# A change to a kernel

A Trainium2 kernel in Tile for eight cores. Each change is traced through the code before it is run; then its result is given, and at the end why.

## The inputs

From the reference program:

~~~python
D_MODEL = 2048
BATCH = 1
SEQ = 256
DEPTH = 2
N_MEM = 256
NUM_MIXERS = 2
N_A = (DEPTH + 1) // 2
N_B = DEPTH // 2
MIX_WIDTH = (3 * D_MODEL) // 4
XA_HEADS = 4
XA_WIDTH = D_MODEL - MIX_WIDTH
XA_DIM = XA_WIDTH // XA_HEADS
HGRN_HEAD_DIM = 128
HGRN_HEADS = MIX_WIDTH // HGRN_HEAD_DIM
GLA_HEADS = 4
GLA_KEY_WIDTH = MIX_WIDTH // 2
GLA_DK = GLA_KEY_WIDTH // GLA_HEADS
GLA_DV = MIX_WIDTH // GLA_HEADS
GLA_GATE_RANK = 16
GLA_GATE_NORMALIZER = 16.0
CHUNK = 64
D_FF = ((8 * D_MODEL // 3 + 255) // 256) * 256
EPS = 1e-6
HGRN_IN = 4 * MIX_WIDTH + XA_WIDTH
GLA_IN = 2 * GLA_KEY_WIDTH + 2 * MIX_WIDTH + GLA_GATE_RANK + XA_WIDTH
kernel_name = "hgrn2_gla_interleaved_memxattn_trunk"
_drawn_inputs = setup_float32
def setup_float32(seed: int = 0) -> dict:
    key = jax.random.key(0)
    ks = jax.random.split(key, 20)
    f32 = jnp.float32
    def nrm(k, shape, scale):
        return jax.random.normal(k, shape, f32) * scale
    def gain(k, shape):
        return 1.0 + 0.02 * jax.random.normal(k, shape, f32)
    return {
        "x": jax.random.normal(ks[0], (BATCH, SEQ, D_MODEL), f32),
        "mem": jax.random.normal(ks[1], (BATCH, N_MEM, D_MODEL), f32),
        "norm_mix": gain(ks[2], (DEPTH, D_MODEL)),
        "norm_ffn": gain(ks[3], (DEPTH, D_MODEL)),
        "norm_mem": gain(ks[4], (D_MODEL,)),
        "norm_final": gain(ks[5], (D_MODEL,)),
        "hgrn_w_in": nrm(ks[6], (N_A, D_MODEL, HGRN_IN), D_MODEL ** -0.5),
        "hgrn_lb_logits": nrm(ks[7], (N_A, MIX_WIDTH), 0.5),
        "hgrn_onorm": gain(ks[8], (N_A, HGRN_HEAD_DIM)),
        "gla_w_in": nrm(ks[9], (N_B, D_MODEL, GLA_IN), D_MODEL ** -0.5),
        "gla_w_gk": nrm(ks[10], (N_B, GLA_GATE_RANK, GLA_KEY_WIDTH), GLA_GATE_RANK ** -0.5),
        "gla_b_gk": nrm(ks[11], (N_B, GLA_KEY_WIDTH), 0.01),
        "gla_onorm": gain(ks[12], (N_B, GLA_DV)),
        "w_mem_kv": nrm(ks[13], (DEPTH, D_MODEL, 2 * XA_WIDTH), D_MODEL ** -0.5),
        "w_out": nrm(ks[14], (DEPTH, D_MODEL, D_MODEL), D_MODEL ** -0.5),
        "w_gate_up": nrm(ks[15], (DEPTH, D_MODEL, 2 * D_FF), D_MODEL ** -0.5),
        "w_down": nrm(ks[16], (DEPTH, D_FF, D_MODEL), D_FF ** -0.5),
    }
def setup_float32(seed=0):
    import zlib
    import numpy as np
    out = dict(_drawn_inputs(seed))
    spreads = {}
    factors = {'norm_ffn': 2.727,
     'norm_mem': 8.0,
     'norm_final': 7.528,
     'hgrn_onorm': 4.132,
     'gla_b_gk': 25.355,
     'gla_onorm': 40.937}
    for name, (base, spread) in spreads.items():
        noise = np.random.default_rng([zlib.crc32(name.encode()), seed]).standard_normal(out[name].shape)
        drawn = base * np.exp(spread * noise) if base else spread * noise
        out[name] = __import__('jax').numpy.asarray(drawn.astype(out[name].dtype))
    for name, factor in factors.items():
        out[name] = (out[name] * factor).astype(out[name].dtype)
    return out
def setup_inputs():
    return {k: jnp.asarray(v).astype(jnp.bfloat16) for k, v in setup_float32(0).items()}
~~~

## The kernel

This version passes the check below. Parts that the changes do not touch are left out, as marked.

~~~python
import concourse.bass as bass
from concourse import mybir
from concourse.masks import make_identity
BF = mybir.dt.bfloat16
F32 = mybir.dt.float32
ALU = mybir.AluOpType
AF = mybir.ActivationFunctionType
AX = mybir.AxisListType.X
D = 2048
T = 128
KT = 16
MIXW = 1536
FF = 704
EPS = 1e-6
ALL = [list(range(8))]
INFLIGHT = 1000 * 1024
class Sched:
    def __init__(self):
        self.clock, self.ev, self.th = 0, {}, []
    def fire(self, name, delay=0):
        self.ev[name] = self.clock + delay
    def spawn(self, prio, gen):
        self.th.append([prio, len(self.th), gen, self.clock, None])
    def run(self):
        while self.th:
            best, soon = None, None
            for t in self.th:
                if t[4] is not None:
                    if t[4] not in self.ev:
                        continue
                    t[3], t[4] = max(t[3], self.ev[t[4]]), None
                if t[3] <= self.clock and (best is None or t[:2] < best[:2]):
                    best = t
# ... lines 34 to 53 left out
def input_shard_spec():
    return {}
def kernel(tc, ins, outs):
    nc = tc.nc
    out = outs[0]
    pid = nc.sync.partition_id()
    head = nc.sync.snap(pid // 2)
# ... lines 61 to 63 left out
    with ExitStack() as es:
        cst = es.enter_context(tc.tile_pool(name="cst", bufs=1))
        wp = es.enter_context(tc.tile_pool(name="wp", bufs=1))
        rp = es.enter_context(tc.tile_pool(name="rp", bufs=1))
        ap_ = es.enter_context(tc.tile_pool(name="act", bufs=1))
        pmm = es.enter_context(tc.tile_pool(name="pmm", bufs=5, space=bass.MemoryType.PSUM))
        psm = es.enter_context(tc.tile_pool(name="psm", bufs=3, space=bass.MemoryType.PSUM))
        wdmas = []
        def wdma(o, i):
            n = 2
            for d in o.shape:
                n *= d
            ins_ = nc.sync.dma_start(out=o, in_=i)
            wdmas.append((ins_, n))
            tot = 0
            for d, z in reversed(wdmas):
                tot += z
                if tot > INFLIGHT and d is not ins_:
                    tc.add_manual_dep(ins_.ins, d.ins.name,
                                      mybir.DependencyInfo(mybir.DependencyClass.Sync, mybir.DependencyReason.DATA),
                                      reason="bounded prefetch queue")
                    break
            return ins_
        def act_t(shape, dt, tag, bufs=1):
            return ap_.tile(shape, dt, name=tag, tag=tag, bufs=bufs)
        def mmt(shape, name):
            return pmm.tile(shape, F32, name=name, tag="mm")
        def smt(shape, name, dt=F32):
            return psm.tile(shape, dt, name=name, tag="sm")
        mm = nc.tensor.matmul
        V, A = nc.vector, nc.scalar
        def bc(ap, axis, n):
            u = ap.unsqueeze(axis)
            s = list(u.shape)
            s[axis] = n
            return u.to_broadcast(s)
        nc.scalar.preload_act_table_set("natural_log_exp_and_others")
        xh = []
        for h in range(2):
            t = wp.tile([128, D], BF, name=f"x{h}", tag=f"gu{h}")
            wdma(t[:], ins["x"][0, h * T:(h + 1) * T, :])
            xh.append(t)
        vec = cst.tile([48, 128], BF, name="vec")
        nc.gpsimd.memset(vec[:], 0.0)
        rows = lambda ap: ap.rearrange("(r c) -> r c", c=128)
        wdma(vec[0:16, :], rows(ins["norm_mix"][0, :]))
        wdma(vec[16:32, :], rows(ins["norm_mem"][:]))
        own = bass.ds(pid * 256, 256)
        wdma(vec[32:34, :], rows(ins["norm_ffn"][0, own]))
        wdma(vec[34:36, :], rows(ins["norm_mix"][1, own]))
        wdma(vec[36:38, :], rows(ins["norm_ffn"][1, own]))
        wdma(vec[38:40, :], rows(ins["norm_final"][own]))
        wdma(vec[40:41, :], ins["hgrn_onorm"][0:1, :])
        wdma(vec[41:43, 0:96], ins["gla_b_gk"][0, bass.ds(head * 192, 192)].rearrange("(r c) -> r c", c=96))
        par_s = pid % 2
        wdma(vec[43:44, :], ins["gla_onorm"][0:1, bass.ds(par_s * 192, 128)])
        wdma(vec[44:45, 0:64], ins["gla_onorm"][0:1, bass.ds(par_s * 192 + 128, 64)])
        xo = cst.tile([128, 2, 256], BF, name="xo")
        wdma(xo[:], ins["x"][0, :, own].rearrange("(h p) c -> p h c", p=128))
        idf = cst.tile([128, 128], F32, name="idf")
        make_identity(nc, idf[:])
        idb = cst.tile([128, 128], BF, name="idb")
        V.tensor_copy(idb[:], idf[:])
        onf = cst.tile([128, 128], F32, name="onf")
        nc.gpsimd.memset(onf[:], 1.0)
        onb = cst.tile([128, 128], BF, name="onb")
        nc.gpsimd.memset(onb[:], 1.0)
        epst = cst.tile([128, 1], F32, name="epst")
        nc.gpsimd.memset(epst[:], EPS)
        one1 = cst.tile([128, 1], F32, name="one1")
        nc.gpsimd.memset(one1[:], 1.0)
        msk = cst.tile([128, 128], F32, name="msk")
        nc.gpsimd.memset(msk[:], 1.0)
        nc.gpsimd.affine_select(out=msk[:], in_=msk[:], compare_op=ALU.is_ge, fill=0.0, base=0,
                                pattern=[[1, 128]], channel_multiplier=-1)
        w0 = {}
        def load_win(key, tag, col, width, src, splits=2):
            parts = []
            n = KT // splits
            for s in range(splits):
                t = wp.tile([128, n, width], BF, name=f"{key}_{s}", tag=tag[s] if isinstance(tag, tuple) else f"{tag}_{s}")
                m = min(n, 2048 // width)
                for q in range(0, n, m):
                    q1 = min(q + m, n)
                    wdma(t[:, q:q1], src[(s * n + q) * 128:(s * n + q1) * 128, col].rearrange("(k p) c -> p k c", p=128))
                parts.append(t)
            f = lambda k, lo, hi: parts[k // n][:, k % n, lo:hi]
            f.parts = parts
            return f
        hin = ins["hgrn_w_in"][0]
        c0 = nc.sync.snap(pid * 128 + head * 128)
        for nm, off in (("f", MIXW), ("q", 0), ("i", 2 * MIXW), ("g", 3 * MIXW)):
            w0[nm] = load_win("w0" + nm, "win" + nm, bass.ds(c0 + off, 256), 256, hin)
        w0["x"] = load_win("w0x", "winx", bass.ds(head * 128 + 4 * MIXW, 128), 128, hin)
        pv_ = smt([128, 48], "pvec", BF)
        nc.tensor.transpose(pv_[:], vec[:], idb[0:48, 0:48])
        vc = cst.tile([128, 48], F32, name="vc")
        V.tensor_copy(vc[:], pv_[:])
        def rs_from_tok(ss_tok, tag, bufs=2):
            lt = act_t([128, 1], F32, tag + "l")
            A.activation(lt[:], ss_tok, AF.Ln, bias=epst[:], scale=1.0 / D)
            rt = act_t([128, 1], F32, tag + "r", bufs)
            A.activation(rt[:], lt[:], AF.Exp, scale=-0.5)
            dg = act_t([128, 128], F32, "dg", 2)
            V.tensor_scalar_mul(dg[:], idf[:], rt[:])
            yield "w", 900
            pb = smt([128, 128], "prs")
            mm(pb[:], lhsT=onf[:], rhs=dg[:], start=True, stop=True)
            rb = act_t([128, 128], F32, tag + "b", bufs)
            V.tensor_copy(rb[:], pb[:])
            yield "p", 230
            return rt, rb
        def gain_T(src, col, hi, lo, tag):
            for g in range(2):
                ps = mmt([128, 512], "pT").bitcast(BF).rearrange("p (k t) -> p k t", t=T)
                for k in range(8):
                    nc.tensor.transpose(ps[:, k, :], src[:, (g * 8 + k) * 128:(g * 8 + k + 1) * 128], idb[:])
                tf = act_t([128, 8, T], F32, "asrc", 2)
                ks = slice(g * 8, g * 8 + 8)
                gb = bc(vc[:, col + g * 8:col + g * 8 + 8], 2, T)
                V.tensor_tensor(hi[:, ks, :], ps, gb, ALU.mult)
                V.tensor_tensor(tf[:], ps, gb, ALU.mult)
                nc.gpsimd.tensor_tensor(lo[:, ks, :], tf[:], hi[:, ks, :], ALU.subtract)
                yield "p", 500
        S = Sched()
        xT, xL, rt0, rb0, hres = [None] * 2, [None] * 2, [None] * 2, [None] * 2, [None] * 2
        def xprep(h):
            ss = act_t([128, 1], F32, f"ssx{h}")
            xT[h] = wp.tile([128, KT, T], BF, name=f"xT{h}", tag=f"dn{h}")
            xL[h] = tl = wp.tile([128, KT, T], BF, name=f"xL{h}", tag=f"wo{h}")
            A.activation(tl[:].rearrange("p k t -> p (k t)"), xh[h][:], AF.Square, accum_out=ss[:])
            yield from gain_T(xh[h], 0, xT[h], tl, "x")
            S.fire(f"xT{h}", 1500)
            rt0[h], rb0[h] = yield from rs_from_tok(ss[:], f"rs{h}")
            S.fire(f"rs0{h}")
            ps = smt([128, 512], "pho").bitcast(BF)[:, 0:256].rearrange("p (a t) -> p a t", t=T)
            for a in range(2):
                nc.tensor.transpose(ps[:, a, :], xo[:, h, a * 128:(a + 1) * 128], idb[:])
            hr = act_t([128, 2, T], F32, f"h{h}", 2)
            V.tensor_copy(hr[:], ps)
            hres[h] = hr
            yield "p", 200
        P_, Q_, X_ = [], [], []
        for h in range(2):
            P_.append(rp.tile([128, 8, 2, T], BF, name=f"P{h}"))
            Q_.append(rp.tile([128, 8, 258], BF, name=f"Q{h}"))
            X_.append(rp.tile([128, 8, T], BF, name=f"X{h}"))
            nc.gpsimd.memset(X_[h][64:128], 0.0)
        cc = es.enter_context(tc.collective(replica_groups=ALL, sems=18,
                                            shared_outs=[t[:] for t in P_ + Q_] + [t[0:64] for t in X_]))
        sems = list(cc.sems)
        def send(dst, src, repeat=None, rearrange=None):
            s = sems.pop(0)
            inc = cc.remote_dma_broadcast_einops(dst, src, remote_sem=s, repeat=repeat, rearrange=rearrange)
            return s, inc, dst
        def recv(tk):
            cc.wait_inc(tk[0], tk[1], acquire=[tk[2]])
        memT = [None]
        def load_mem():
            ts = []
            for m in range(2):
                t = wp.tile([128, D], BF, name=f"mem{m}", tag=f"gu{2 + m}")
                wdma(t[:], ins["mem"][0, m * 128:(m + 1) * 128, :])
                ts.append(t)
            hi = [wp.tile([128, KT, 128], BF, name=f"memT{m}", tag=f"dn{2 + m}") for m in range(2)]
            lo = [wp.tile([128, KT, 128], BF, name=f"memL{m}", tag=f"gu{4 + m}") for m in range(2)]
            return ts, hi, lo
        def mem_prep(tiles, mT):
            ts, hi, lo = tiles
            for m in range(2):
                ss = act_t([128, 1], F32, f"ssm{m}")
                A.activation(lo[m][:].rearrange("p k t -> p (k t)"), ts[m][:], AF.Square, accum_out=ss[:])
                yield from gain_T(ts[m], 16, hi[m], lo[m], "m")
                r, b = yield from rs_from_tok(ss[:], f"rm{m}", 1)
                mT.append((hi[m], lo[m], r, b))
                S.fire(f"mem{m}", 1500)
        def load_kv(l):
            kv = ins["w_mem_kv"][l]
            wk = load_win(f"wk{l}", "wk" if l == 0 else ("gu6",), bass.ds(head * 128, 128), 128, kv,
                          splits=2 - l)
            wv = load_win(f"wv{l}", "wv" if l == 0 else ("gu7",), bass.ds(pid * 64 + 512, 64), 64, kv, splits=1)
            return wk, wv
# ... lines 246 to 251 left out
        def kv_proj(l, w, mT):
            wk, wv = w
            for m in range(2):
                yield "e", f"mem{m}"
                hi, lo, rt, rb = mT[m]
                kp = mmt([128, 128], f"kp{l}")
                for k in range(KT):
                    mm(kp[:], lhsT=wk(k, 0, 128), rhs=hi[:, k, :], start=k == 0, stop=False)
                    mm(kp[:], lhsT=wk(k, 0, 128), rhs=lo[:, k, :], start=False, stop=k == KT - 1)
                    if k % 4 == 3:
                        yield "p", 480
                V.tensor_tensor(KTs[l][:, m * 128:m * 128 + 128], kp[:], rb[:], ALU.mult)
                vp = mmt([128, 64], f"vp{l}")
                for k in range(KT):
                    mm(vp[:], lhsT=hi[:, k, :], rhs=wv(k, 0, 64), start=k == 0, stop=k == KT - 1)
                    if k % 8 == 7:
                        yield "p", 350
                A.activation(Vts[l][:, m, 64 * l:64 * l + 64], vp[:], AF.Copy, scale=rt[:])
            S.fire(f"kv{l}", 300)
        def xatt(l, h, xq_ps, rt, dst):
# ... lines 272 to 296 left out
            PT = act_t([128, 2, T], BF, "xPT", 2)
# ... lines 298 to 305 left out
        def decay_k(c, kk, np_, ne, nsub, scl):
            L = T // nsub
            r = c[:].rearrange("p e (i s) -> p e i s", s=L)[:, :, :, L // 2 - 1]
            ks = act_t([np_, ne, nsub, T], BF, "gks")
            for e in range(ne):
                dk = act_t([np_, nsub, T], F32, "gdk")
                for i in range(nsub):
                    V.tensor_scalar(dk[:, i], c[:, e], r[:, e, i:i + 1], 60.0 / scl, ALU.subtract, ALU.min)
                A.activation(dk[:], dk[:], AF.Exp, scale=scl)
                V.tensor_tensor(ks[:, e], dk[:], bc(kk[:, e], 1, nsub), ALU.mult)
            return ks
        def decay_q(c, np_, ne, nsub, scl):
            L = T // nsub
            r = c[:].rearrange("p e (i s) -> p e i s", s=L)[:, :, :, L // 2 - 1]
            dq = act_t([np_, ne, T], F32, "gdq")
            V.tensor_tensor(dq[:].rearrange("p e (i s) -> p e i s", s=L),
                            c[:].rearrange("p e (i s) -> p e i s", s=L), bc(r, 3, L), ALU.subtract)
            A.activation(dq[:], dq[:], AF.Exp, scale=-scl)
            return dq
        def decay_state_k(c, kk, np_, ne, scl, tagp):
            ncl = act_t([np_, ne], F32, tagp + "ncl")
            V.tensor_scalar_mul(ncl[:], c[:, :, T - 1], -scl)
            ed = act_t([np_, ne, T], F32, tagp + "ed")
            for e in range(ne):
                A.activation(ed[:, e], c[:, e], AF.Exp, scale=scl, bias=ncl[:, e:e + 1])
            kd = act_t([np_, ne, T], BF, tagp + "kd")
            V.tensor_tensor(kd[:], ed[:], kk[:], ALU.mult)
            return kd
        def decay_inter_q(c, qs, np_, ne, scl, tagp):
            ei = act_t([np_, ne, T], F32, tagp + "ed")
            A.activation(ei[:], c[:], AF.Exp, scale=-scl)
            qi = act_t([np_, ne, T], BF, tagp + "qi")
            V.tensor_tensor(qi[:], qs[:], ei[:], ALU.mult)
            return qi
        def softplus_neg(xc, shape, tag):
            A.activation(xc, xc, AF.Exp, scale=-1.0)
            A.activation(xc, xc, AF.Ln, bias=one1[0:shape[0], :])
            return xc
        def clamp_x(ps, rb, n, tag):
            xs = act_t([128, n, T], F32, tag + "x")
            V.tensor_tensor(xs[:], ps, bc(rb[:], 1, n), ALU.mult)
            xc = act_t([128, n, T], F32, tag + "c")
            V.tensor_scalar_max(xc[:], xs[:], -40.0)
            return xs, xc
        S0 = [None]
        pr0 = [{}, {}]
        ARR0 = {"f": 9500, "q": 12500, "i": 15500, "g": 18500, "x": 20500}
        def in0(h):
            yield "e", f"xT{h}"
            for nm in ("f", "q", "i", "g", "x"):
                yield "t", ARR0[nm]
                if nm == "i":
                    ps = mmt([128, 256], f"I{h}")
                    for k in range(KT):
                        mm(ps[:], lhsT=xT[h][:, k, :], rhs=w0["i"](k, 0, 256), start=k == 0, stop=k == KT - 1)
                        if k % 8 == 7:
                            yield "p", 880
                elif nm == "x":
                    ps = mmt([128, T], f"X{h}")
                    for k in range(KT):
                        mm(ps[:], lhsT=w0["x"](k, 0, 128), rhs=xT[h][:, k, :], start=k == 0, stop=False)
                        mm(ps[:], lhsT=w0["x"](k, 0, 128), rhs=xL[h][:, k, :], start=False, stop=k == KT - 1)
                        if k % 4 == 3:
                            yield "p", 480
                else:
                    ps = mmt([128, 2, T], f"{nm}{h}")
                    for e in range(2):
                        for k in range(KT):
                            mm(ps[:, e, :], lhsT=w0[nm](k, e * 128, e * 128 + 128), rhs=xT[h][:, k, :],
                               start=k == 0, stop=k == KT - 1)
                            if k % 8 == 7:
                                yield "p", 480
                pr0[h][nm] = ps
                S.fire(f"{nm}0{h}")
            S.fire(f"in0{h}")
        def hgrn(h, ysend):
# ... lines 382 to 385 left out
            P = pr0[h]
# ... lines 387 to 408 left out
            yield "w", 3500
            sT = smt([128, 2, T], "sT")
            for e in range(2):
                for i in range(4):
                    mm(sT[:, e, i * 32:(i + 1) * 32], lhsT=ks[:, e, i, :], rhs=qp[:, e, i * 32:(i + 1) * 32],
                       start=True, stop=True)
            yield "p", 500
            AT = act_t([128, 2, T], BF, "AT")
            V.tensor_tensor(AT[:], sT[:], bc(msk[:], 1, 2), ALU.mult)
            yield "e", f"i0{h}"
            v = act_t([128, 256], BF, "v", 2)
            A.activation(v[:], P["i"][:], AF.Copy, scale=rt[:])
            yield "w", 600
            o = smt([128, 2, T], "o")
            for e in range(2):
                mm(o[:, e], lhsT=v[:, e * 128:(e + 1) * 128], rhs=AT[:, e], start=True, stop=h == 0)
                if h == 1:
                    mm(o[:, e], lhsT=S0[0][:, e], rhs=qi[:, e], start=False, stop=True)
            yield "p", 300
            sq = act_t([128, 2, T], BF, "sq")
            A.activation(sq[:], o[:], AF.Square)
            yield "e", f"g0{h}"
            xg, sg = clamp_x(P["g"][:], rb, 2, "g")
            softplus_neg(sg[:], [128], "")
            A.activation(sg[:], sg[:], AF.Exp, scale=-1.0)
            gg = act_t([128, 2, T], F32, "gg")
            V.scalar_tensor_tensor(gg[:], xg[:], vc[:, 40:41], sg[:], ALU.mult, ALU.mult)
            yield "w", 600
            sb = smt([128, 2, T], "ssb")
            mm(sb[:], lhsT=onb[:], rhs=sq[:], start=True, stop=True)
            yield "p", 130
            rr = act_t([128, 2, T], F32, "ged")
            A.activation(rr[:], sb[:], AF.Ln, bias=epst[:], scale=1.0 / 128)
            A.activation(rr[:], rr[:], AF.Exp, scale=-0.5)
            V.tensor_tensor(gg[:], gg[:], rr[:], ALU.mult)
            V.tensor_tensor(ysend[:], o[:], gg[:], ALU.mult)
            tky[h] = send(P_[h][:], ysend[:], repeat="R p a t -> S p R a t")
            S.fire(f"y0{h}", 4500)
            if h == 0:
                kd = decay_state_k(c, kk, 128, 2, 1.0, "g")
                yield "w", 1500
                pk = smt([128, 512], "pkd").bitcast(BF)[:, 0:256].rearrange("p (e t) -> p e t", t=T)
                for e in range(2):
                    nc.tensor.transpose(pk[:, e, :], kd[:, e, :], idb[:])
# ... lines 453 to 464 left out
        def xatt0(h):
            yield "e", f"x0{h}"
            yield "e", f"rs0{h}"
            if h == 1:
                yield "e", "xatt00"
            yield from xatt(0, h, pr0[h]["x"][:], rt0[h], xsd[h][:])
            tkx[h] = send(X_[h][0:64], xsd[h][:], repeat="R p f -> S p R f")
            S.fire(f"xs0{h}", 4500)
            S.fire(f"xatt0{h}")
        S1 = [None]
        pr1 = [{}, {}]
        def in1(h):
            yield "e", f"hr10{h}"
            w, hT = w1, st[h]["hT"]
            G = mmt([128, 2, T], f"G1{h}")
            K = mmt([96, 2, T], f"K{h}")
            Q = mmt([96, 2, T], f"Q1{h}")
            def tile(ps, nm, lo, hi):
                for k in range(KT):
                    mm(ps, lhsT=w[nm](k, lo, hi), rhs=hT(k), start=k == 0, stop=k == KT - 1)
                    if k % 8 == 7:
                        yield "p", 480
# ... lines 487 to 502 left out
            X = mmt([128, T], f"X1{h}")
            pr1[h]["x"] = X
            yield from tile(X[:], "x", 0, 128)
            S.fire(f"x1{h}")
        def gla(h, ysend):
            if h == 1:
# ... lines 509 to 514 left out
            yield "w", 300
            gk = smt([96, 2, T], "gk")
            for j in range(2):
                mm(gk[:, j], lhsT=wgk[:, j * 96:(j + 1) * 96], rhs=gl[:], start=True, stop=True)
            yield "p", 130
            sp = act_t([96, 2, T], F32, "fc")
            for j in range(2):
                V.tensor_scalar(sp[:, j], gk[:, j], vc[0:96, 41 + j:42 + j], -40.0, ALU.add, ALU.max)
            softplus_neg(sp[:], [96], "")
            c = act_t([96, 2, T], F32, "c")
            for e in range(2):
                V.tensor_tensor_scan(c[:, e], onf[0:96, :], sp[:, e], 0.0, ALU.mult, ALU.add)
            yield "w", 2000
            yield "e", f"k1{h}"
            kk = act_t([96, 2, T], F32, "kk")
            V.tensor_tensor(kk[:], P["k"][:], bc(rb[0:96, :], 1, 2), ALU.mult)
            ks = decay_k(c, kk, 96, 2, 2, sc)
            dq = decay_q(c, 96, 2, 2, sc)
            yield "e", f"q1{h}"
            qs = act_t([96, 2, T], F32, "qx")
            V.scalar_tensor_tensor(qs[:], P["q"][:], 192.0 ** -0.5, bc(rb[0:96, :], 1, 2), ALU.mult, ALU.mult)
            qp = act_t([96, 2, T], BF, "gqp")
            V.tensor_tensor(qp[:], qs[:], dq[:], ALU.mult)
            if h == 1:
                qi = decay_inter_q(c, qs, 96, 2, sc, "g")
            yield "w", 1500
            sT = smt([128, T], "sT1")
            for i in range(2):
                for e in range(2):
                    mm(sT[:, i * 64:(i + 1) * 64], lhsT=ks[:, e, i, :], rhs=qp[:, e, i * 64:(i + 1) * 64],
                       start=e == 0, stop=e == 1)
            yield "p", 250
            AT = act_t([128, T], BF, "AT")
            V.tensor_tensor(AT[:], sT[:], msk[:], ALU.mult)
            yield "e", f"v1{h}"
            v = act_t([128, 384], BF, "v", 2)
            vs = act_t([128, 384], BF, "v1s")
            A.activation(vs[:], P["v"][:], AF.Copy, scale=rt[:])
            V.tensor_copy(v[:, 0:192], vs[:, bass.ds(par * 192, 192)])
            V.tensor_copy(v[:, 192:384], vs[:, bass.ds((1 - par) * 192, 192)])
            yield "w", 900
            o = smt([128, 3, T], "o1")
            for j in range(3):
                mm(o[:, j], lhsT=v[:, j * 128:(j + 1) * 128], rhs=AT[:], start=True, stop=h == 0)
                if h == 1:
                    for e in range(2):
                        mm(o[:, j], lhsT=S1[0][:, e, j * 128:(j + 1) * 128], rhs=qi[:, e], start=False, stop=e == 1)
            yield "p", 400
            sq = act_t([128, 3, T], BF, "sq")
            A.activation(sq[:], o[:], AF.Square)
            yield "e", f"g1{h}"
            xs, sg = clamp_x(P["g"][:], rb, 2, "g")
            softplus_neg(sg[:], [128], "")
            A.activation(sg[:], sg[:], AF.Exp, scale=-1.0)
            gg = act_t([128, 2, T], F32, "gg")
            for e in range(2):
                V.scalar_tensor_tensor(gg[:, e], xs[:, e], vc[:, 43 + e:44 + e], sg[:, e], ALU.mult, ALU.mult)
            yield "w", 500
            sb = smt([128, T], "ssb1")
            for j in range(3):
                mm(sb[:], lhsT=onb[:], rhs=sq[:, j], start=j == 0, stop=j == 2)
            yield "p", 200
            rr = act_t([128, T], F32, "ged")
            A.activation(rr[:], sb[:], AF.Ln, bias=epst[:], scale=1.0 / 384)
            A.activation(rr[:], rr[:], AF.Exp, scale=-0.5)
            V.tensor_tensor(gg[:], gg[:], bc(rr[:], 1, 2), ALU.mult)
            V.tensor_tensor(ysend[:, 0], o[:, 0], gg[:, 0], ALU.mult)
            V.tensor_tensor(ysend[0:64, 1], o[0:64, 1], gg[0:64, 1], ALU.mult)
            S.fire(f"yv1{h}")
            if h == 0:
                kd = decay_state_k(c, kk, 96, 2, sc, "g")
                yield "w", 1500
                pk = smt([128, 512], "pkd1").bitcast(BF)[:, 0:192].rearrange("p (e t) -> p e t", t=96)
                for e in range(2):
                    nc.tensor.transpose(pk[:, e, :], kd[:, e, :], idb[0:96, 0:96])
# ... lines 590 to 601 left out
        def xatt1(h):
            yield "e", f"x1{h}"
            yield "e", f"rs10{h}"
            if h == 1:
                yield "e", "xatt10"
            yield from xatt(1, h, pr1[h]["x"][:], st[h]["rt"], ys[h][64:128, 1, :])
            S.fire(f"xatt1{h}")
            yield "e", f"yv1{h}"
            tky[h] = send(P_[h][:], ys[h][:], repeat="R p a t -> S p R a t")
            S.fire(f"y1{h}", 4500)
        def put_ss(msg, p):
            V.tensor_copy(msg[:, 256:257], p)
            V.tensor_tensor(msg[:, 257:258], p, msg[:, 256:257], ALU.subtract)
        st = [{}, {}]
        def h_exchange(h, hn, gcol, key):
            sq = act_t([128, 2, T], BF, "hsq")
            A.activation(sq[:], hn[:], AF.Square)
            msg = act_t([128, 258], BF, f"msg{h}")
            V.tensor_tensor(msg[:, 0:256].rearrange("p (a t) -> p a t", t=T), hn[:],
                            bc(vc[:, gcol:gcol + 2], 2, T), ALU.mult)
            yield "w", 700
            p = smt([128, 1], "pss")
            for a in range(2):
                mm(p[:], lhsT=sq[:, a], rhs=onb[:, 0:1], start=a == 0, stop=a == 1)
            put_ss(msg, p[:])
            yield "p", 130
            tk = send(Q_[h][:], msg[:], repeat="R p f -> S p R f")
            yield "w", 3800
            recv(tk)
            st[h]["hT"] = lambda k, h=h: Q_[h][:, k // 2, (k % 2) * T:(k % 2 + 1) * T]
            S.fire(f"hr{key}{h}")
            ss = act_t([128, 1], F32, f"ssr{h}", 2)
            V.reduce_sum(ss[:], Q_[h][:, :, 256:258], axis=mybir.AxisListType.XY)
            st[h]["rt"], st[h]["rb"] = yield from rs_from_tok(ss[:], f"rs{h}")
            S.fire(f"rs{key}{h}")
        def load_out0():
            w = ins["w_out"][0]
            tl = []
            for s in range(2):
                t = wp.tile([128, 6, 256], BF, name=f"wo0_{s}", tag=f"wo{s}")
                wdma(t[:], w[s * 768:(s + 1) * 768, own].rearrange("(k p) c -> p k c", p=128))
                tl.append(t)
            t = wp.tile([128, 8, 256], BF, name="wo0_x", tag="wo2")
            nc.gpsimd.memset(t[64:128], 0.0)
            wdma(t[0:64], w[1536:2048, own].rearrange("(k p) c -> p k c", p=64))
            return tl, t
        def out0(h):
            yield "e", f"xs0{h}"
            yield "e", f"y0{h}"
            recv(tkx[h])
            recv(tky[h])
            tl, tx = wo0
            ps = mmt([128, 2, T], f"po{h}")
            for a in range(2):
                cs = slice(a * 128, a * 128 + 128)
                for r in range(8):
                    mm(ps[:, a], lhsT=tx[:, r, cs], rhs=X_[h][:, r, :], start=r == 0, stop=False)
                for hd in range(12):
                    j, m = hd // 3, hd % 3
                    R, e = (2 * j, m) if m < 2 else (2 * j + 1, 1)
                    mm(ps[:, a], lhsT=tl[hd // 6][:, hd % 6, cs], rhs=P_[h][:, R, e, :], start=False, stop=hd == 11)
                yield "p", 1000
            hn = act_t([128, 2, T], F32, f"h{h}", 2)
            V.tensor_tensor(hn[:], ps[:], hres[h][:], ALU.add)
            hres[h] = hn
            S.fire("out0" + str(h))
            yield from h_exchange(h, hn, 32, "f0")
        def load_out1():
            w = ins["w_out"][1]
            yr = w[0:1536, own].rearrange("(r q) c -> q r c", q=192)
            t0 = wp.tile([128, 8, 256], BF, name="wo1_0", tag="wo0")
            wdma(t0[:], yr[0:128])
            t1 = wp.tile([128, 8, 256], BF, name="wo1_1", tag="wo1")
            wdma(t1[0:64], yr[128:192])
            wdma(t1[64:128], w[1536:2048, own].rearrange("(r p) c -> p r c", p=64))
            return t0, t1
        def out1(h):
# ... lines 679 to 682 left out
            for a in range(2):
                cs = slice(a * 128, a * 128 + 128)
                for r in range(8):
                    for e in range(2):
                        mm(ps[:, a], lhsT=w[e][:, r, cs], rhs=P_[h][:, r, e, :],
                           start=r == 0 and e == 0, stop=r == 7 and e == 1)
                yield "p", 1000
            hn = act_t([128, 2, T], F32, f"h{h}", 2)
            V.tensor_tensor(hn[:], ps[:], hres[h][:], ALU.add)
            hres[h] = hn
            S.fire("out1" + str(h))
            yield from h_exchange(h, hn, 36, "f1")
        def load_gu(l):
            w = ins["w_gate_up"][l]
            tl = []
            for s in range(8):
                t = wp.tile([128, 2, 2 * FF], BF, name=f"gu{l}_{s}", tag=f"gu{s}")
                rws = slice(s * 256, (s + 1) * 256)
                for d0, s0, n in ((0, 0, FF), (768, 8 * FF, 640), (704, 8 * FF + 640, 64)):
                    wdma(t[:, :, d0:d0 + n], w[rws, bass.ds(pid * FF + s0, n)].rearrange("(k p) c -> p k c", p=128))
                tl.append(t)
            return lambda k, lo: tl[k // 2][:, k % 2, lo:lo + 128]
        dnx = wp.tile([128, D], BF, name="dnx")
        nc.gpsimd.memset(dnx[64:128, :], 0.0)
        at2 = [cst.tile([128, 2, T], BF, name=f"at2_{h}") for h in range(2)]
        for h in range(2):
            nc.gpsimd.memset(at2[h][64:128, 1, :], 0.0)
        def load_dn(l):
            w = ins["w_down"][l]
            tl = []
            for s in range(4):
                t = wp.tile([128, 5, 512], BF, name=f"dn{l}_{s}", tag=f"dn{s}")
                cs = slice(s * 512, s * 512 + 512)
                wdma(t[:], w[bass.ds(pid * FF, 640), cs].rearrange("(k p) c -> p k c", p=128))
                if s == 0:
                    wdma(dnx[0:64, :], w[bass.ds(pid * FF + 640, 64), :])
                tl.append(t)
            return tl
        BANKS = [[0, 128, 768, 896], [256, 384, 1024, 1152], [512, 640, 1280]]
        def gu(l, h):
# ... lines 723 to 725 left out
            by_k = l == 0 and h == 0
            bk = [mmt([128, 4, T], f"gu{h}{b}") for b in range(3)] if by_k else [None] * 3
            def one(b, k):
                for j, lo in enumerate(BANKS[b]):
                    mm(bk[b][:, j, :], lhsT=w(k, lo), rhs=hT(k),
                       start=k == 0 and j == 0, stop=k == KT - 1, skip_group_check=True)
# ... lines 732 to 765 left out
        def dn(l, h):
# ... lines 767 to 771 left out
            for s in range(4):
# ... lines 773 to 780 left out
                if s % 2 == 0:
                    A.copy(dst, ps[:])
                else:
                    V.tensor_copy(dst, ps[:])
            S.fire(f"dn{l}{h}")
            tk = send(P_[h][:], src[:], rearrange="R p S a t -> S p R a t")
            yield "w", 4500
            recv(tk)
            ps = mmt([128, 2, T], f"rd{h}")
            for r in range(8):
                mm(ps[:], lhsT=idb[:], rhs=P_[h][:, r], start=r == 0, stop=r == 7)
            yield "p", 1000
            hn = act_t([128, 2, T], F32, f"h{h}", 2)
            V.tensor_tensor(hn[:], ps[:], bc(st[h]["rb"][:], 1, 2), ALU.mult)
            V.tensor_tensor(hn[:], hn[:], hres[h][:], ALU.add)
            hres[h] = hn
            if l == 0:
                yield from h_exchange(h, hn, 34, "10" if False else "1" + "0")
            else:
                yield from final(h, hn)
        def final(h, hn):
            sq = act_t([128, 2, T], BF, "hsq")
            A.activation(sq[:], hn[:], AF.Square)
            yield "w", 500
            pt = smt([128, 257], "pfin")
            for a in range(2):
                mm(pt[:, a * 128:(a + 1) * 128], lhsT=hn[:, a], rhs=dgain[:, a], start=True, stop=True)
            for a in range(2):
                mm(pt[:, 256:257], lhsT=sq[:, a], rhs=onb[:, 0:1], start=a == 0, stop=a == 1)
            msg = act_t([128, 258], BF, f"msg{h}")
            A.copy(msg[:, 0:256], pt[:, 0:256])
            put_ss(msg, pt[:, 256:257])
            yield "p", 600
            tk = send(Q_[h][:], msg[:], repeat="R p f -> S p R f")
            yield "w", 3800
            recv(tk)
            ss = act_t([128, 1], F32, f"ssr{h}", 2)
            V.reduce_sum(ss[:], Q_[h][:, :, 256:258], axis=mybir.AxisListType.XY)
            lt_ = act_t([128, 1], F32, f"flt{h}")
            A.activation(lt_[:], ss[:], AF.Ln, bias=epst[:], scale=1.0 / D)
            rt = act_t([128, 1], F32, f"frt{h}")
            A.activation(rt[:], lt_[:], AF.Exp, scale=-0.5)
            fo = wp.tile([128, 8, 256], BF, name=f"fo{h}", tag=f"gu{h}")
            V.tensor_scalar_mul(fo[:], Q_[h][:, :, 0:256], rt[:])
            nc.sync.dma_start(out=out[0, h * T:(h + 1) * T, :], in_=fo[:].rearrange("p r c -> p (r c)"))
        ys = [act_t([128, 2, T], BF, f"ys{h}") for h in range(2)]
        xsd = [act_t([64, T], BF, f"xsd{h}") for h in range(2)]
        gl = cst.tile([128, T], BF, name="gl")
        nc.gpsimd.memset(gl[:], 0.0)
        wgk = cst.tile([128, 192], BF, name="wgk")
        nc.gpsimd.memset(wgk[:], 0.0)
        dgain = cst.tile([128, 2, 128], F32, name="dgain")
        tkx, tky = [None, None], [None, None]
        wgu, wdn = {}, {}
        mT = []
        mems = load_mem()
        wkv0 = load_kv(0)
        wkv1 = load_kv(1)
        wo0 = wo1 = None
        def loader():
            nonlocal wo0, wo1
            yield "e", "in00"
            yield "e", "in01"
# ... lines 844 to 846 left out
            wdn[0] = load_dn(0)
            gin = ins["gla_w_in"][0]
            wdma(wgk[64:80, :], ins["gla_w_gk"][0, :, bass.ds(head * 192, 192)])
            w1["g"] = load_win("w1g", "wing", bass.ds(pid * 192 + 3072, 256), 256, gin)
            for j_, p_ in enumerate(w1["g"].parts):
                wdma(p_[:, :, 192:208], gin[j_ * 1024:(j_ + 1) * 1024, 4608:4624].rearrange("(k p) c -> p k c", p=128))
            w1["k"] = load_win("w1k", "winf", bass.ds(head * 192 + 768, 256), 256, gin)
            w1["q"] = load_win("w1q", "winq", bass.ds(head * 192, 256), 256, gin)
            w1["v"] = load_win("w1v", "wini", bass.ds(head * 384 + 1536, 384), 384, gin)
            w1["x"] = load_win("w1x", "winx", bass.ds(head * 128 + 4624, 128), 128, gin)
            for a in range(2):
                V.tensor_scalar_mul(dgain[:, a], idf[:], vc[:, 38 + a:39 + a])
            yield "e", "out01"
            wo1 = load_out1()
            yield "e", "gue01"
            wgu[1] = load_gu(1)
            yield "e", "dn01"
            wdn[1] = load_dn(1)
        w1 = {}
        S.spawn(0, loader())
        for h in range(2):
            S.spawn(1 + h, xprep(h))
            S.spawn(20 + h, in0(h))
            S.spawn(5 + h, hgrn(h, ys[h]))
            S.spawn(7 + h, xatt0(h))
            S.spawn(3 + h, out0(h))
            S.spawn(7 + h, xatt1(h))
            S.spawn(5 + h, gla(h, ys[h]))
            S.spawn(3 + h, out1(h))
            S.spawn(30 + h, in1(h))
            for l in range(2):
                S.spawn(24 + 2 * h, gu(l, h))
                S.spawn(23 + 2 * h, dn(l, h))
        def mem_thread():
            yield "t", 18000
            yield from mem_prep(mems, mT)
        S.spawn(22, mem_thread())
        S.spawn(22, kv_proj(0, wkv0, mT))
        S.spawn(28, kv_proj(1, wkv1, mT))
        S.run()
~~~

## The check

Each version is built for the chip and then run in the instruction-level simulator with its race detector on. The run must end, and the outputs must be finite and agree with the reference within bounds. A version can fail by a data race, a semaphore race, a deadlock, NaN or inf, wrong values, a read of memory that it has not written, or a refusal by the build. The simulator fills memory that was never written with NaN and refuses most reads of bytes that still belong to an earlier tile. Tile gives a tile its slot at its first write; tiles of one tag take their slots in the order in which the code first writes them, while other ready work may be reordered; a deadlock over slots is found when the kernel is built. The race detector takes semaphore waits and drains, with what follows from them, as order. Queue order serves between TensorE's matmuls and transposes, except in the row-tile case below; on another engine it does not order a compute instruction's write after an earlier compute instruction's read, whatever the distance. It also counts as data races, when nothing orders them, two engines on one PSUM bank and 32-partition quadrant, reads included; two matmuls from different row tiles of one tiling mode into one bank and quadrant; and two Pool instructions in which different Q7 cores both read or both write the same 16 partitions, the cores being counted from each operand's start partition. A wait on an engine's compute instruction covers its earlier compute instructions. Most reads of SBUF or PSUM bytes last written under another tensor's name are refused, padding included.

## Change 1, to the kernel above

~~~diff
--- before.py
+++ after.py
@@ -13,7 +13,8 @@
 FF = 704
 EPS = 1e-6
 ALL = [list(range(8))]
-INFLIGHT = 1000 * 1024
+INFLIGHT = 1330 * 1024
+PIECE = 1024
 class Sched:
     def __init__(self):
         self.clock, self.ev, self.th = 0, {}, []
@@ -97,29 +98,33 @@
             s = list(u.shape)
             s[axis] = n
             return u.to_broadcast(s)
-        nc.scalar.preload_act_table_set("natural_log_exp_and_others")
         xh = []
         for h in range(2):
             t = wp.tile([128, D], BF, name=f"x{h}", tag=f"gu{h}")
-            wdma(t[:], ins["x"][0, h * T:(h + 1) * T, :])
+            for c_ in range(2):
+                cs = slice(c_ * 1024, c_ * 1024 + 1024)
+                wdma(t[:, cs], ins["x"][0, h * T:(h + 1) * T, cs])
             xh.append(t)
-        vec = cst.tile([48, 128], BF, name="vec")
-        nc.gpsimd.memset(vec[:], 0.0)
         rows = lambda ap: ap.rearrange("(r c) -> r c", c=128)
-        wdma(vec[0:16, :], rows(ins["norm_mix"][0, :]))
-        wdma(vec[16:32, :], rows(ins["norm_mem"][:]))
         own = bass.ds(pid * 256, 256)
-        wdma(vec[32:34, :], rows(ins["norm_ffn"][0, own]))
-        wdma(vec[34:36, :], rows(ins["norm_mix"][1, own]))
-        wdma(vec[36:38, :], rows(ins["norm_ffn"][1, own]))
-        wdma(vec[38:40, :], rows(ins["norm_final"][own]))
-        wdma(vec[40:41, :], ins["hgrn_onorm"][0:1, :])
-        wdma(vec[41:43, 0:96], ins["gla_b_gk"][0, bass.ds(head * 192, 192)].rearrange("(r c) -> r c", c=96))
         par_s = pid % 2
-        wdma(vec[43:44, :], ins["gla_onorm"][0:1, bass.ds(par_s * 192, 128)])
-        wdma(vec[44:45, 0:64], ins["gla_onorm"][0:1, bass.ds(par_s * 192 + 128, 64)])
+        vec = cst.tile([33, 128], BF, name="vec")
+        nc.scalar.dma_start(out=vec[0:16, :], in_=rows(ins["norm_mix"][0, :]))
+        nc.scalar.dma_start(out=vec[16:32, :], in_=rows(ins["norm_mem"][:]))
+        nc.scalar.dma_start(out=vec[32:33, :], in_=ins["hgrn_onorm"][0:1, :])
+        nc.scalar.preload_act_table_set("natural_log_exp_and_others")
+        vec2 = cst.tile([12, 128], BF, name="vec2")
+        nc.gpsimd.memset(vec2[:], 0.0)
         xo = cst.tile([128, 2, 256], BF, name="xo")
-        wdma(xo[:], ins["x"][0, :, own].rearrange("(h p) c -> p h c", p=128))
+        def load_late():
+            wdma(vec2[0:2, :], rows(ins["norm_ffn"][0, own]))
+            wdma(vec2[2:4, :], rows(ins["norm_mix"][1, own]))
+            wdma(vec2[4:6, :], rows(ins["norm_ffn"][1, own]))
+            wdma(vec2[6:8, :], rows(ins["norm_final"][own]))
+            wdma(vec2[8:10, 0:96], ins["gla_b_gk"][0, bass.ds(head * 192, 192)].rearrange("(r c) -> r c", c=96))
+            wdma(vec2[10:11, :], ins["gla_onorm"][0:1, bass.ds(par_s * 192, 128)])
+            wdma(vec2[11:12, 0:64], ins["gla_onorm"][0:1, bass.ds(par_s * 192 + 128, 64)])
+            wdma(xo[:], ins["x"][0, :, own].rearrange("(h p) c -> p h c", p=128))
         idf = cst.tile([128, 128], F32, name="idf")
         make_identity(nc, idf[:])
         idb = cst.tile([128, 128], BF, name="idb")
@@ -142,7 +147,7 @@
             n = KT // splits
             for s in range(splits):
                 t = wp.tile([128, n, width], BF, name=f"{key}_{s}", tag=tag[s] if isinstance(tag, tuple) else f"{tag}_{s}")
-                m = min(n, 2048 // width)
+                m = min(n, PIECE // width)
                 for q in range(0, n, m):
                     q1 = min(q + m, n)
                     wdma(t[:, q:q1], src[(s * n + q) * 128:(s * n + q1) * 128, col].rearrange("(k p) c -> p k c", p=128))
@@ -155,10 +160,11 @@
         for nm, off in (("f", MIXW), ("q", 0), ("i", 2 * MIXW), ("g", 3 * MIXW)):
             w0[nm] = load_win("w0" + nm, "win" + nm, bass.ds(c0 + off, 256), 256, hin)
         w0["x"] = load_win("w0x", "winx", bass.ds(head * 128 + 4 * MIXW, 128), 128, hin)
-        pv_ = smt([128, 48], "pvec", BF)
-        nc.tensor.transpose(pv_[:], vec[:], idb[0:48, 0:48])
-        vc = cst.tile([128, 48], F32, name="vc")
-        V.tensor_copy(vc[:], pv_[:])
+        pv_ = smt([128, 512], "pvec").bitcast(BF)[:, 0:33]
+        nc.tensor.transpose(pv_, vec[:], idb[0:33, 0:33])
+        vc = cst.tile([128, 33], F32, name="vc")
+        V.tensor_copy(vc[:], pv_)
+        vc2 = cst.tile([128, 12], F32, name="vc2")
         def rs_from_tok(ss_tok, tag, bufs=2):
             lt = act_t([128, 1], F32, tag + "l")
             A.activation(lt[:], ss_tok, AF.Ln, bias=epst[:], scale=1.0 / D)
@@ -196,13 +202,22 @@
             S.fire(f"xT{h}", 1500)
             rt0[h], rb0[h] = yield from rs_from_tok(ss[:], f"rs{h}")
             S.fire(f"rs0{h}")
-            ps = smt([128, 512], "pho").bitcast(BF)[:, 0:256].rearrange("p (a t) -> p a t", t=T)
+        def late():
+            yield "t", 30000
+            pv2 = smt([128, 512], "pvec2").bitcast(BF)[:, 0:12]
+            nc.tensor.transpose(pv2, vec2[:], idb[0:12, 0:12])
+            V.tensor_copy(vc2[:], pv2)
+            for h in range(2):
+                ps = smt([128, 512], "pho").bitcast(BF)[:, 0:256].rearrange("p (a t) -> p a t", t=T)
+                for a in range(2):
+                    nc.tensor.transpose(ps[:, a, :], xo[:, h, a * 128:(a + 1) * 128], idb[:])
+                hr = act_t([128, 2, T], F32, f"h{h}", 2)
+                V.tensor_copy(hr[:], ps)
+                hres[h] = hr
             for a in range(2):
-                nc.tensor.transpose(ps[:, a, :], xo[:, h, a * 128:(a + 1) * 128], idb[:])
-            hr = act_t([128, 2, T], F32, f"h{h}", 2)
-            V.tensor_copy(hr[:], ps)
-            hres[h] = hr
-            yield "p", 200
+                V.tensor_scalar_mul(dgain[:, a], idf[:], vc2[:, 6 + a:7 + a])
+            yield "p", 500
+            S.fire("late")
         P_, Q_, X_ = [], [], []
         for h in range(2):
             P_.append(rp.tile([128, 8, 2, T], BF, name=f"P{h}"))
@@ -223,7 +238,9 @@
             ts = []
             for m in range(2):
                 t = wp.tile([128, D], BF, name=f"mem{m}", tag=f"gu{2 + m}")
-                wdma(t[:], ins["mem"][0, m * 128:(m + 1) * 128, :])
+                for c_ in range(2):
+                    cs = slice(c_ * 1024, c_ * 1024 + 1024)
+                    wdma(t[:, cs], ins["mem"][0, m * 128:(m + 1) * 128, cs])
                 ts.append(t)
             hi = [wp.tile([128, KT, 128], BF, name=f"memT{m}", tag=f"dn{2 + m}") for m in range(2)]
             lo = [wp.tile([128, KT, 128], BF, name=f"memL{m}", tag=f"gu{4 + m}") for m in range(2)]
@@ -349,7 +366,7 @@
             return xs, xc
         S0 = [None]
         pr0 = [{}, {}]
-        ARR0 = {"f": 9500, "q": 12500, "i": 15500, "g": 18500, "x": 20500}
+        ARR0 = {"f": 8000, "q": 11000, "i": 14000, "g": 17000, "x": 19000}
         def in0(h):
             yield "e", f"xT{h}"
             for nm in ("f", "q", "i", "g", "x"):
@@ -416,7 +433,7 @@
             AT = act_t([128, 2, T], BF, "AT")
             V.tensor_tensor(AT[:], sT[:], bc(msk[:], 1, 2), ALU.mult)
             yield "e", f"i0{h}"
-            v = act_t([128, 256], BF, "v", 2)
+            v = act_t([128, 256], BF, "v", 1)
             A.activation(v[:], P["i"][:], AF.Copy, scale=rt[:])
             yield "w", 600
             o = smt([128, 2, T], "o")
@@ -432,7 +449,7 @@
             softplus_neg(sg[:], [128], "")
             A.activation(sg[:], sg[:], AF.Exp, scale=-1.0)
             gg = act_t([128, 2, T], F32, "gg")
-            V.scalar_tensor_tensor(gg[:], xg[:], vc[:, 40:41], sg[:], ALU.mult, ALU.mult)
+            V.scalar_tensor_tensor(gg[:], xg[:], vc[:, 32:33], sg[:], ALU.mult, ALU.mult)
             yield "w", 600
             sb = smt([128, 2, T], "ssb")
             mm(sb[:], lhsT=onb[:], rhs=sq[:], start=True, stop=True)
@@ -519,7 +536,7 @@
             yield "p", 130
             sp = act_t([96, 2, T], F32, "fc")
             for j in range(2):
-                V.tensor_scalar(sp[:, j], gk[:, j], vc[0:96, 41 + j:42 + j], -40.0, ALU.add, ALU.max)
+                V.tensor_scalar(sp[:, j], gk[:, j], vc2[0:96, 8 + j:9 + j], -40.0, ALU.add, ALU.max)
             softplus_neg(sp[:], [96], "")
             c = act_t([96, 2, T], F32, "c")
             for e in range(2):
@@ -547,7 +564,7 @@
             AT = act_t([128, T], BF, "AT")
             V.tensor_tensor(AT[:], sT[:], msk[:], ALU.mult)
             yield "e", f"v1{h}"
-            v = act_t([128, 384], BF, "v", 2)
+            v = act_t([128, 384], BF, "v", 1)
             vs = act_t([128, 384], BF, "v1s")
             A.activation(vs[:], P["v"][:], AF.Copy, scale=rt[:])
             V.tensor_copy(v[:, 0:192], vs[:, bass.ds(par * 192, 192)])
@@ -568,7 +585,7 @@
             A.activation(sg[:], sg[:], AF.Exp, scale=-1.0)
             gg = act_t([128, 2, T], F32, "gg")
             for e in range(2):
-                V.scalar_tensor_tensor(gg[:, e], xs[:, e], vc[:, 43 + e:44 + e], sg[:, e], ALU.mult, ALU.mult)
+                V.scalar_tensor_tensor(gg[:, e], xs[:, e], vc2[:, 10 + e:11 + e], sg[:, e], ALU.mult, ALU.mult)
             yield "w", 500
             sb = smt([128, T], "ssb1")
             for j in range(3):
@@ -618,7 +635,7 @@
             A.activation(sq[:], hn[:], AF.Square)
             msg = act_t([128, 258], BF, f"msg{h}")
             V.tensor_tensor(msg[:, 0:256].rearrange("p (a t) -> p a t", t=T), hn[:],
-                            bc(vc[:, gcol:gcol + 2], 2, T), ALU.mult)
+                            bc(vc2[:, gcol:gcol + 2], 2, T), ALU.mult)
             yield "w", 700
             p = smt([128, 1], "pss")
             for a in range(2):
@@ -639,13 +656,16 @@
             tl = []
             for s in range(2):
                 t = wp.tile([128, 6, 256], BF, name=f"wo0_{s}", tag=f"wo{s}")
-                wdma(t[:], w[s * 768:(s + 1) * 768, own].rearrange("(k p) c -> p k c", p=128))
+                for k0 in (0, 3):
+                    wdma(t[:, k0:k0 + 3], w[s * 768 + k0 * 128:s * 768 + (k0 + 3) * 128, own]
+                         .rearrange("(k p) c -> p k c", p=128))
                 tl.append(t)
             t = wp.tile([128, 8, 256], BF, name="wo0_x", tag="wo2")
             nc.gpsimd.memset(t[64:128], 0.0)
             wdma(t[0:64], w[1536:2048, own].rearrange("(k p) c -> p k c", p=64))
             return tl, t
         def out0(h):
+            yield "e", "late"
             yield "e", f"xs0{h}"
             yield "e", f"y0{h}"
             recv(tkx[h])
@@ -665,7 +685,7 @@
             V.tensor_tensor(hn[:], ps[:], hres[h][:], ALU.add)
             hres[h] = hn
             S.fire("out0" + str(h))
-            yield from h_exchange(h, hn, 32, "f0")
+            yield from h_exchange(h, hn, 0, "f0")
         def load_out1():
             w = ins["w_out"][1]
             yr = w[0:1536, own].rearrange("(r q) c -> q r c", q=192)
@@ -691,7 +711,7 @@
             V.tensor_tensor(hn[:], ps[:], hres[h][:], ALU.add)
             hres[h] = hn
             S.fire("out1" + str(h))
-            yield from h_exchange(h, hn, 36, "f1")
+            yield from h_exchange(h, hn, 4, "f1")
         def load_gu(l):
             w = ins["w_gate_up"][l]
             tl = []
@@ -713,7 +733,9 @@
             for s in range(4):
                 t = wp.tile([128, 5, 512], BF, name=f"dn{l}_{s}", tag=f"dn{s}")
                 cs = slice(s * 512, s * 512 + 512)
-                wdma(t[:], w[bass.ds(pid * FF, 640), cs].rearrange("(k p) c -> p k c", p=128))
+                for k0, k1 in ((0, 3), (3, 5)):
+                    wdma(t[:, k0:k1], w[bass.ds(pid * FF + k0 * 128, (k1 - k0) * 128), cs]
+                         .rearrange("(k p) c -> p k c", p=128))
                 if s == 0:
                     wdma(dnx[0:64, :], w[bass.ds(pid * FF + 640, 64), :])
                 tl.append(t)
@@ -795,7 +817,7 @@
             V.tensor_tensor(hn[:], hn[:], hres[h][:], ALU.add)
             hres[h] = hn
             if l == 0:
-                yield from h_exchange(h, hn, 34, "10" if False else "1" + "0")
+                yield from h_exchange(h, hn, 2, "10")
             else:
                 yield from final(h, hn)
         def final(h, hn):
@@ -834,6 +856,7 @@
         wgu, wdn = {}, {}
         mT = []
         mems = load_mem()
+        load_late()
         wkv0 = load_kv(0)
         wkv1 = load_kv(1)
         wo0 = wo1 = None
@@ -854,8 +877,6 @@
             w1["q"] = load_win("w1q", "winq", bass.ds(head * 192, 256), 256, gin)
             w1["v"] = load_win("w1v", "wini", bass.ds(head * 384 + 1536, 384), 384, gin)
             w1["x"] = load_win("w1x", "winx", bass.ds(head * 128 + 4624, 128), 128, gin)
-            for a in range(2):
-                V.tensor_scalar_mul(dgain[:, a], idf[:], vc[:, 38 + a:39 + a])
             yield "e", "out01"
             wo1 = load_out1()
             yield "e", "gue01"
@@ -880,6 +901,7 @@
         def mem_thread():
             yield "t", 18000
             yield from mem_prep(mems, mT)
+        S.spawn(2, late())
         S.spawn(22, mem_thread())
         S.spawn(22, kv_proj(0, wkv0, mT))
         S.spawn(28, kv_proj(1, wkv1, mT))
~~~

### Trace

**1. Inventory in diff order.**
- Constants: `INFLIGHT` goes to 1330 KiB; `PIECE` = 1024 is new.
- `x` loads are split into two column halves. The table preload moves after three ACT-queue DMAs.
- `vec` shrinks to [33,128] with no memset. New `vec2` [12,128] keeps a memset; `load_late` fills `vec2` and `xo`.
- `load_win` piece size comes from `PIECE`.
- `pv_` becomes a bf16 view of a bank in tag `sm`; `vc` is [128,33] and `vc2` [128,12].
- `xprep` loses its residual transposes. New thread `late` does `vc2`, `hres` and `dgain`.
- Memory loads are split; `ARR0` is earlier.
- Tag `v` goes from two buffers to one, in hgrn and gla.
- Gain columns are renumbered; `out0` waits on `late`; the w_out and w_down loads are split.
- The `dgain` lines leave the loader. `load_late()` is called after `load_mem()`, and `late` is spawned at priority 2.

Parts of gla, hgrn, in1, loader, out1, run and xatt are left out and not guessed at.

**2. Is every byte of `vec` written without the memset?** The writes are rows 0:16, 16:32 and 32:33, each 128 columns wide: 2048/128 = 16 rows, 16 rows, then the 128-wide `hgrn_onorm` row. All 33 rows are covered, so the transpose reads no NaN. The DMAs are issued from ACT, a legal HWDGE issuer, and are plain copies without a cast.

**3. Is `vec2` covered?** Its memset precedes the DMAs in the code and Tile orders the overlap. Rows 0:2, 2:4, 4:6 and 6:8 take 256 values each; rows 8:10 take 96 columns; row 10 takes 128; row 11 takes 64. The remaining columns of rows 8, 9 and 11 hold zero. They feed only `vc2` partitions at or above 96 (columns 8 and 9) and 64 (column 11), as in the old layout.

**4. The odd transpose.** `nc.tensor.transpose(pv_, vec[:], idb[0:33, 0:33])` gives 33 bf16 outputs per partition. The Trainium skill's PSUM page says that a 2-byte transpose writes pairs into whole words, the last unpaired slot being joined by zero. So columns 0..31 form 16 aligned words, and column 32 goes with a zero in column 33. The view starts at the tile's start, and the tile is a full bank of 1024 bf16 slots, so column 33 belongs to the same tile and nothing reads it. `V.tensor_copy(vc[:], pv_)` reads 33 written columns. The other transpose, of 12 columns, is even. Both use rows from partition 0, so no second row tile is involved.

**5. Do the new columns match?** Layout: `norm_ffn[0]` at 0, `norm_mix[1]` at 2, `norm_ffn[1]` at 4, `norm_final` at 6, gate bias at 8, `gla_onorm` at 10. The uses are `h_exchange(..., 0, "f0")`, `4, "f1"`, `2, "10"`, dgain `6 + a`, bias `8 + j` and onorm `10 + e`. The old numbers minus 32 or 33 agree: 32, 36, 34 and 38 become 0, 4, 2 and 6, while 41 and 43 become 8 and 10. `vc[:, 32:33]` is `hgrn_onorm`. `gain_T` keeps 0 and 16, which reach column 31. No mismatch.

**6. Are `vc2`, `hres` and `dgain` traced before their readers?** `late` sets `hres[0]` and `hres[1]`, writes `vc2` and `dgain`, then fires `late`. `out0` begins with `yield "e", "late"`, ahead of its read of `hres[h]` and its `h_exchange`. The readers in gla run after `in1`, which waits on `hr10`, an exchange fired only by `dn` of layer 0, which needs out0's exchange. `final` is later still. `dgain` and `xo` are bound before `S.run()`, so the closure finds them. `load_late()` is called before `S.run()`, so its DMAs are traced before `late` reads. Shapes: `idf` [128,128] times `vc2[:, 6+a:7+a]` [128,1] into `dgain[:, a]`, on VectorE, all SBUF.

**7. Can `late` lock the three `sm` slots?** It writes `pv2` and two `pho` tiles in a row. Each is released by its own `V.tensor_copy`, whose other needs are `vc2` or an `h{h}` slot. Tag `h{h}` has two buffers, and `late` is its first user for each h. `xo` and `vec2` wait on nothing that `late` feeds. So each tile passes through a slot and returns it, with no hold while waiting for a second. Hgrn's `o`, which is held until after `ssb`, may be live at that moment; by itself it leaves two slots, and further holders, such as `ssb`, are possible, some of them in left-out lines. These transient tiles add no edge from a holder back to itself.

**8. Does `v` with one buffer make a cycle?** In hgrn, `v` of h = 1 waits for the release of h = 0's tile, whose last reader is presumably the state product, in left-out lines. The printed code of h = 1 uses `S0[0][:, e]` in the `o` matmuls, and between the `v` write and that use stands only `yield "w", 600`; the earlier printed waits are times and `i0`. Any wait on the state must therefore sit upstream of `v`, or a None would be indexed. The state product is then normally traced before the second `v`.

The same holds in gla with `S1[0]`, where only `yield "w", 900` lies between. There `c`, also single-buffered, is read by `decay_state_k` at the end of h = 0 as well.

Between hgrn(1) and gla(0): hgrn(1)'s `v` is freed by its own `o` matmuls, which need an `sm` slot. gla(0) at that point may hold `sT`, one slot of three, waiting for `AT`, which those `o` matmuls also free. No loop is visible.

**9. Split loads.**
- With `PIECE`, width 256 gives m = 4: q = 0, 4 over n = 8. Width 128 gives m = 8, width 384 gives m = 2 (q = 0, 2, 4, 6), and width 64 gives m = 16.
- `w_out`: k0 = 0 and 3 cover rows s*768 .. +384 and +384 .. +768.
- `w_down`: (0,3) and (3,5) cover 384 and 256 rows, together 640.
- x and mem halves cover 0..1024 and 1024..2048.

All tile bytes are filled. `wdma` still adds dependencies only on earlier DMAs, so the larger window makes no backward edge.

**10. Space and collectives.** New `vec2` and `vc2` cost about 256 + 48 bytes; `v` gives back 768 bytes, so the sum falls. The sends per half stay X, two y, two dn partials and four Q, nine in all, matching 18 semaphores.

**11. Weighing.** No fault is found. The riskiest new access is the second `v` in its only slot, closed by the `S0[0]` and `S1[0]` indexing, which forces the state to exist earlier. Next is the odd transpose, closed by the full-bank `smt([128, 512], "pvec")`. The remaining doubt is slot order in unseen lines. The forecast is a pass.

Verdict before the run: it passes the check (chance of passing: 84 in 100).

### Result

The version passed the check.

## Why change 1 passed

A near version was refused by the build:

~~~text
ValueError: Not enough space for pool "act" with 55.59375 kb per partition, max_allocated=0 in MemoryType.SB. There was 55.375 kb per partition left
Pool allocated at kernel.py:85
~~~

From that version to this one:

~~~diff
--- before.py
+++ after.py
@@ -434,5 +434,5 @@
             V.tensor_tensor(AT[:], sT[:], bc(msk[:], 1, 2), ALU.mult)
             yield "e", f"i0{h}"
-            v = act_t([128, 256], BF, "v", 2)
+            v = act_t([128, 256], BF, "v", 1)
             A.activation(v[:], P["i"][:], AF.Copy, scale=rt[:])
             yield "w", 600
@@ -565,5 +565,5 @@
             V.tensor_tensor(AT[:], sT[:], msk[:], ALU.mult)
             yield "e", f"v1{h}"
-            v = act_t([128, 384], BF, "v", 2)
+            v = act_t([128, 384], BF, "v", 1)
             vs = act_t([128, 384], BF, "v1s")
             A.activation(vs[:], P["v"][:], AF.Copy, scale=rt[:])
~~~

The place most easily broken is SBUF space. The change adds to `cst`: `vec2` at 256 bytes per partition and `vc2` at 48, while `vc` shrinks from 192 to 132. That is 244 bytes net before padding.

The near version shows the effect. Pool `act` asked for 55.59375 kb and 55.375 kb was left, a shortfall of 0.21875 kb or 224 bytes. The only lines that differ are the two `act_t(..., "v", 2)` calls, now `"v", 1`.

Tiles of one tag share slots sized to the largest tile, here `[128, 384]` BF, 768 bytes. One slot fewer brings the request to 54.84375 kb, 544 bytes under what was left. Against the passing kernel the change takes 768 bytes away and adds about 244, so it had to fit. The limit comes from the message, the sizes from the code.

The price is that the second `v` waits for the first one's readers. Neither the build nor the run met a cycle. In the printed code `S0[0][:, e]` and `S1[0][:, e, ...]` are indexed just after `v` is written, with only a time wait between, so the state of the first half is traced by the time of that indexing; the printed lines alone do not show it traced before the second `v`. The lines that make the state are left out.

On a chip. No chip run of this version is shown, and a pass in the simulator leaves that open.

The trace in hindsight. Step 10 holds the deciding balance: "`v` gives back 768 bytes, so the sum falls". It is right, though it leaves out the 60 bytes saved by `vc` and is given as a side check. The trace ranked the one-slot cycle of step 8 as the riskiest access; the near run shows that space was the tight limit, and that the one slot is what makes the version fit.



Steps 6, 7 and 8 rest partly on left-out lines of gla and hgrn ("presumably the state product"). Step 11 treats the indexing as closing the question of the second `v`, which is firmer than the printed code: another thread can be traced during `yield "w", 600`, so the indexing forces the state to exist before the `o` matmuls, not before `v` is written. The pass settles the doubt about a slot deadlock in this build. It does not show which unseen line releases `v`.

To carry over. When a change adds small constant tiles to an SBUF that is nearly full, set their bytes per partition against those it gives back, counting a shared tag at its largest tile times its buffers. Then check that the tag with fewer buffers has its earlier readers traced before the next write.
